# A change to a kernel

A Trainium2 kernel in raw Bass. Each change is traced through the code before it is run; then its result is given, and at the end why.

## The inputs

From the reference program:

~~~python
D_MODEL = 2048
BATCH = 1
SEQ = 256
DEPTH = 1
MIX_WIDTH = D_MODEL
RWKV_WIDTH = MIX_WIDTH // 2
RWKV_HEAD = 64
RWKV_HEADS = RWKV_WIDTH // RWKV_HEAD
DECAY_LORA = 64
AAA_LORA = 64
GATE_LORA = 160
RWKV_LN_EPS = 64e-5
ATT_WIDTH = MIX_WIDTH - RWKV_WIDTH
ATT_HEAD = 128
ATT_HEADS = ATT_WIDTH // ATT_HEAD
ATT_KV_HEADS = 2
IDX_HEADS = 16
IDX_HEAD = 64
TOPK_MAX = 256
Q_BLOCK = 128
ROPE_THETA = 500000.0
N_MEM = 256
CROSS_HEADS = 4
CROSS_HEAD = 128
D_FF = 4 * D_MODEL
NORM_EPS = 1e-5
RWKV_SPLITS = (RWKV_WIDTH, RWKV_WIDTH, RWKV_WIDTH, DECAY_LORA, AAA_LORA, GATE_LORA)
ATT_SPLITS = (ATT_WIDTH, ATT_KV_HEADS * ATT_HEAD, ATT_KV_HEADS * ATT_HEAD,
              IDX_HEADS * IDX_HEAD, IDX_HEAD, IDX_HEADS)
RWKV_COLS = sum(RWKV_SPLITS)
ATT_COLS = sum(ATT_SPLITS)
IN_COLS = RWKV_COLS + ATT_COLS
GRID_W = 64
CTX_LEN = 256
N_MIXERS = 3
N_MOD = 6
EPS = 1e-6
NEG_INF = -1e30
D_FF_2 = 5632
FFN_CONV = 3
CHUNK = 128
A_WIDTH = 2 * D_MODEL
A_GROUPS = 16
NA_HEADS = 16
def setup_inputs(seed=0):
    out = dict(first_inputs(seed))
    for name, value in second_inputs(seed + 1).items():
        if name != "x":
            out[name + "_2"] = value
    return out
def setup_inputs(seed=0):
    import zlib
    import numpy as np
    out = dict(_drawn_inputs(seed))
    spreads = {}
    factors = {'a0': 3.11,
     'k_k': 3.615,
     'lnx_w': 5.928,
     'lnx_b': 6.297,
     'norm_cross': 8.0,
     'norm_mem': 8.0,
     'norm_mlp': 7.546,
     'ffn_conv_b_2': 5.219}
    for name, (base, spread) in spreads.items():
        noise = np.random.default_rng([zlib.crc32(name.encode()), seed]).standard_normal(out[name].shape)
        drawn = base * np.exp(spread * noise) if base else spread * noise
        out[name] = jnp.asarray(drawn.astype(out[name].dtype))
    for name, factor in factors.items():
        out[name] = (out[name] * factor).astype(out[name].dtype)
    return out
~~~

## The kernel

This version passes the check below. Parts that the changes do not touch are left out, as marked.

~~~python
from contextlib import ExitStack
import numpy as np
import concourse.bass as bass
from concourse import mybir
F32 = mybir.dt.float32
F32R = mybir.dt.float32r
I32 = mybir.dt.int32
U8 = mybir.dt.uint8
ALU = mybir.AluOpType
ACT = mybir.ActivationFunctionType
AX_X = mybir.AxisListType.X
P = 128
T = 256
D = 2048
DC = D // P
RW = 1024
RWT = RW // P
CH = 64
# ... lines 19 to 25 left out
EPS_HEAD = 64e-5
# ... lines 27 to 34 left out
for _name, _w in [("spare", 24), ("norm_mix", DC), ("norm_cross", DC), ("norm_mem", DC), ("norm_mlp", DC), ("norm_final", DC),
                  ("norm_g0", DC), ("norm_g1", DC), ("final_g", DC), ("c", DC), ("ada_b", 96), ("g_v", AWC),
                  ("conv", FF2C * 8), ("mu", 27), ("w0", RWT), ("a0", RWT), ("k_k", RWT), ("k_a", RWT),
                  ("r_k", RWT), ("lnx_w", RWT), ("lnx_b", RWT), ("inv_freq", 2), ("i64", CH),
# ... lines 39 to 43 left out
T_LORA, T_QI, T_Q, T_KA, T_VA, T_K, T_R, T_V = 0, 3, 11, 19, 21, 23, 31, 39
# ... lines 45 to 48 left out
TW = T + 1
# ... lines 50 to 57 left out
    def wait(self, eng, g, i, name):
        eng.wait_ge(self.sems[g], len(self.names) * i + self.order(i).index(name) + 1)
    def done(self, ins, g, name):
        i, k = divmod(self.next[g], len(self.names))
        assert self.order(i)[k] == name, (self.order(i)[k], name)
        self.next[g] += 1
        ins.then_inc(self.sems[g], 1)
def make_mixers(nc, at, sem, A, K, e):
    proj, par, col, one, ps, ident, act_in = (e[x] for x in "proj par col one ps ident act_in".split())
    apart, preload = e["apart"], e["preload"]
    O1, O2, O3 = e["O_HI"], e["O_ACT"] + 16 * K, e["O_KV"]
    lanes = range(2)
# ... lines 70 to 72 left out
    OS = O2 + 11 * K + 640
# ... lines 74 to 76 left out
    def sets(name, shape, off, first):
        return [at(f"{name}{q}", shape, first[q] if q < 2 else OR + 12 * K + 9 * K * (q - 2) + off) for q in range(4)]
    ar = sets("ar", [P, 2, T], 0, (OA, OA + 2 * K))
    bk = sets("bk", [P, 2, T], 2 * K, (OA + 4 * K, OA + 6 * K))
    gg = sets("gg", [P, T], 5 * K, (O3 + 5 * K + 512, OS))
    bo = sets("bo", [P, T], 6 * K, (OS + K, OS + 2 * K))
    e1 = sets("e1", [P, 4, CH + 1], 7 * K, (O3 + 6 * K + 512, OS + 3 * K))
    rk = sets("rk", [P, 8], 7 * K + 1088, (e["O_HL"] + 9 * K + 768, e["O_HL"] + 9 * K + 800))
    W = 9 * K
    OP = OR + 36 * K
    def temps(name, shape, early, early_stride, late, late_stride):
        first, rest = lane(name + "_", shape, early, early_stride), lane(name, shape, late, late_stride)
        return [first, rest, rest, rest]
    tb = temps("tb", [P, 2, T], OT0, 6 * K, OP, W)
    kk = temps("kk", [P, T], OT0 + 2 * K, 6 * K, OP + 2 * K, W)
# ... lines 92 to 95 left out
    kq = temps("kq", [P, T], O2 + K, 4 * K, OP + 7 * K, W)
# ... lines 97 to 110 left out
    yq = lane("yq", [P, T], O2 + 9 * K + 512, K)
    rv = lane("rv", [P, 8], O2 + 11 * K + 512, 32)
    mk = at("mk", [P, 9, P], O3)
    blk = at("blk", [P, 2, P], O3 + 4 * K + 512)
    m_tri = mk[:, 0:1, :].to_broadcast([P, 4, P])
# ... lines 116 to 137 left out
    PD = steps("prep_d", "km kv kk cs k2 bp bo at b0 bk rt", "km kv cs k2 bp kk bo at b0 bk rt")
    PA = steps("prep_a", "kq gg root sg aa am e1 e2 ta tb tc", "kq root sg aa gg am e1 e2 ta tb tc")
    PT = steps("prep_t", "kn wa g rb bs tr")
    CD = steps("core_d", "l0 l1 x0 t0 x1 z1 x2 z2 x3 z3 x4 z4 x5 r2 mt1 mt2 n0 n1 n2 s2 s3")
    CA = steps("core_a", "ey zw c1 c2 c3 c4 c5 ac y1")
    CT = steps("core_t", "ll ln w p1 q1 p2 q2 p3 q3 p4 q4 p5 q5 au ry mn s1 s2 yy")
    YD = steps("tail_d", "yd ve vi yn yo yg lo")
    YA = steps("tail_a", "yq vr hi")
    YT = steps("tail_t", "va vb")
# ... lines 147 to 175 left out
    def loads(act):
        act.dma_start(blk[:, :, :], A["const"][:, C_BLK1:C_BLK1 + 2, :]).then_inc(mk_in, 16)
# ... lines 178 to 185 left out
    tiles = lambda n: (proj[:, T_R + n, 1:TW], proj[:, T_K + n, 1:TW], proj[:, T_V + n, 1:TW])
# ... lines 187 to 207 left out
    def gpsimd(pool, sum_squares):
# ... lines 209 to 220 left out
        pool.dma_start(posi[:, :], A["pos"].to_broadcast([P, T])).then_inc(pos_in, 16)
# ... lines 222 to 231 left out
        for q in (2, 3, 0, 1):
            link(pool.tensor_scalar(ang, tp[:, 2, :], col("inv_freq", q // 2), None, ALU.mult))
# ... lines 234 to 247 left out
        swap_halves("q1", T_Q + 2, "r3q")
        evacuated(5)
        swap_halves("q2", T_Q + 4, "q0q")
        swap_halves("q3", T_Q + 6, "q1q")
        evacuated(6)
        swap_halves("k0", T_KA, "q2q")
        ID.wait(pool, 0, 0, "a711")
        for b, (src, pre) in enumerate(((sc, "c"), (bias, "d"))):
            if b:
                JD.wait(pool, 0, 0, "bi")
            for tb in range(2):
                v = src[:, 0:P] if tb == 0 else src[:, P:384]
                JP.done(pool.affine_select(out=v, in_=v, pattern=[[-1, P * (tb + 1)]], compare_op=ALU.is_ge,
                                           fill=-1e30, base=P * tb, channel_multiplier=1), 0, f"{pre}{tb}")
        for k in range(8):
            HD.wait(pool, 0, 0, f"rc{k}")
            for b, name in enumerate("ab"):
                v = sm[k][:, 0:P] if b == 0 else sm[k][:, P:384]
                HP.done(pool.tensor_scalar(v, v, sx_[:, k, 2 + b:3 + b], None, ALU.mult), 0, f"n{name}{k}")
    BANKS = [dict(kn=lambda g: 2 * g, wa=lambda g: 2 * g + 1, g=lambda g: 2 * g, rb=lambda g: 4 + 2 * g, bs=lambda g: 2 * g,
                  tr=lambda g: 2 * g, tv=lambda g: 2 * g + 1),
             dict(kn=lambda g: 4 * g + 2, wa=lambda g: 4 * g + 3, g=lambda g: 4 * g + 2, rb=lambda g: 4 * g + 2,
# ... lines 270 to 279 stand in the diff
            if i:
                PT.wait(act, g, i - 1, "kn")
            PA.done(act.activation(kq[i][g][:, :], tiles(n)[1], ACT.Square, scale=col("k_k", n)), g, "kq")
    def gate_a(act, i):
        for g in lanes:
            PT.wait(act, g, i, "g")
            PA.done(act.activation(gg[2 * (i % 2) + g][:, :], bank(i, g, "g")[:, T:2 * T], ACT.Copy), g, "gg")
    def root_k_a(act, i):
        for g in lanes:
            q = 2 * (i % 2) + g
            PD.wait(act, g, i, "km")
            PA.done(act.activation(rk[q][:, 0:4], rk[q][:, 0:4], ACT.Sqrt), g, "root")
    def sigmoids_a(act, i):
        for g in lanes:
            n = 2 * i + g
            PT.wait(act, g, i, "wa")
            PA.done(act.activation(sg[i][g][:, :], bank(i, 0, "wa")[:, g * T:(g + 1) * T], ACT.Sigmoid, bias=col("w0", n)), g, "sg")
            PA.done(act.activation(aa[i][g][:, :], bank(i, 1, "wa")[:, g * T:(g + 1) * T], ACT.Sigmoid, bias=col("a0", n)), g, "aa")
    def key_gain_a(act, i):
        for g in lanes:
            n = 2 * i + g
            PA.wait(act, g, i, "aa")
            PA.done(act.activation(am[i][g][:, :], aa[i][g][:, :], ACT.Identity, scale=col("k_a", n), bias=omka[:, n:n + 1]),
                    g, "am")
    def decays_a(act, i):
        for g in lanes:
            q = 2 * (i % 2) + g
            PD.wait(act, g, i, "cs")
            PA.done(act.activation(e1[q][:, :, 1:CH + 1], chunks(cs[i][g][:, :]), ACT.Exp, scale=-C_HALF), g, "e1")
            PA.done(act.activation(e2[i][g][:, :], cs[i][g][:, :], ACT.Exp, scale=C_HALF), g, "e2")
    def turned_a(act, i):
        for g in lanes:
            PT.wait(act, g, i, "tr")
            PA.done(act.activation(aw[i][g][:, :, :, 0:CH], by_head(bank(i, g, "tr")[:, 0:T]), ACT.Copy), g, "ta")
            PA.done(act.activation(tm[i][g][:, 0, :, :], bank(i, g, "tr")[:, T:2 * T].rearrange("p (a b) -> p a b", a=2),
                                   ACT.Copy), g, "tb")
            PA.done(act.activation(tm[i][g][:, 1:3, :, :], bank(i, g, "tv").rearrange("p (a b c) -> p a b c", a=2, b=2),
# ... lines 317 to 323 left out
    def scalar(act, split_first):
# ... lines 325 to 327 left out
        def unit(i):
            for g in lanes:
                CA.done(act.activation(xx[g][:, :, :, :].rearrange("p a b c -> p (a b) c"),
                                       i64.unsqueeze(1).to_broadcast([P, 8, CH]), ACT.Copy), g, "ey")
        def applied_v(i):
            for g in lanes:
                CT.wait(act, g, i, "w")
                CA.done(act.activation(aw[i][g][:, :, :, CH:P], ps[:, 4 * g + 2, 0:T].rearrange("p (h b f) -> p h b f", h=2, b=2),
                                       ACT.Copy), g, "zw")
        def product(i, lv):
            for g in lanes:
                CT.wait(act, g, i, f"p{lv}")
                CA.done(act.activation(half(pp[g][:, :, :], lv, 0), packed(ps[:, 4 * g, 0:P], lv), ACT.Copy), g, f"c{lv}")
        def applied(i):
            for g in lanes:
                CT.wait(act, g, i, "au")
                CA.done(act.activation(pa[g][:, :, :, :], ps[:, 4 * g, :].rearrange("p (a b c) -> p a b c", a=2, b=2),
# ... lines 345 to 347 left out
            for g in lanes:
                CD.wait(act, g, i, "r2")
                CA.done(act.activation(swap(y1[g][:, :]), ps[:, 4 * g + 1:4 * g + 3, P:T].rearrange("p c (b t) -> p c b t", b=2),
                                       ACT.Copy), g, "y1")
        def variance(i):
            for g in lanes:
                YD.wait(act, g, i, "yd")
                YA.done(act.activation(yq[g][:, :], y1[g][:, :], ACT.Square), g, "yq")
# ... lines 356 to 358 left out
            for g in lanes:
                YD.wait(act, g, i, "ve")
                YA.done(act.activation(rv[g][:, 0:4], rv[g][:, 0:4], ACT.Sqrt), g, "vr")
        def high(i):
            for g in lanes:
                for z in lanes:
                    YD.wait(act, z, i, "yg")
                YA.done(act.activation(act_in[:, 2 * i + g, 0:T], yq[g][:, :], ACT.Copy), g, "hi")
# ... lines 367 to 479 left out
    def index_vector(dve, n):
        def d(name, ins, chain=False):
# ... lines 482 to 484 left out
        def rope(name, tile, cosine):
            x = proj[:, tile:tile + 2, 1:TW]
            g, landed = SWAPPED[name]
            table = lambda q: tab[:, q:q + 1, :].to_broadcast([P, 2, T])
# ... lines 489 to 492 left out
        def scaled_tables(k):
            d(f"tb{k}", dve.tensor_tensor(tab[:, 2 * k:2 * k + 2, :], tab[:, 2 * k:2 * k + 2, :],
                                          e["rmix"][:, :].unsqueeze(1).to_broadcast([P, 2, T]), ALU.mult), True)
        def add_scores(j):
            IA.wait(dve, 0, 0, f"rl{j}")
            for hd in range(2):
                for b in range(2):
                    s = slice(0, P) if b == 0 else slice(P, 384)
# ... lines 501 to 535 left out
        if n == 72:
            dve.wait_ge(mk_in, 32)
            dve.tensor_scalar(omka, col("k_a", 0, RWT), -1.0, 1.0, ALU.mult, ALU.add).then_inc(pre_d, 1)
# ... lines 539 to 558 left out
        def jd(name, ins, chain=False):
# ... lines 560 to 577 left out
    def index_tensor(pe, g, s):
        def scores(j):
            o = score_bank(j)
            for b in range(2):
                for hd in range(2):
                    q = slice(CH * hd, CH * hd + CH)
# ... lines 584 to 587 left out
        if (g, s) == (3, 5):
            evacuated(3)
            pe.wait_ge(pre_a, 3)
            for b in range(2):
                ins = pe.transpose(ps[:, 3, b * P:(b + 1) * P], proj[:, T_KI, 1 + b * P:1 + (b + 1) * P], ident[:, :])
# ... lines 593 to 623 left out
        if (g, s) == (7, 3):
            evacuated(7)
            for v in range(2):
                for b in range(2):
                    ins = pe.transpose(ps[:, 1, (2 * v + b) * P:(2 * v + b + 1) * P],
                                       proj[:, T_VA + v, 1 + b * P:1 + (b + 1) * P], ident[:, :])
# ... lines 630 to 635 left out
            evacuated(9)
            norm_k_t(pe, 0)
            lora_t(pe, 0)
            gate_t(pe, 0)
        if (g, s) == (10, 0):
            for z in lanes:
                PD.wait(pe, z, 0, "km")
                PA.wait(pe, z, 0, "aa")
        if (g, s) == (10, 3):
            evacuated(10)
            spread_k_t(pe, 0)
        if (g, s) == (11, 0):
            for z in lanes:
                PD.wait(pe, z, 0, "kk")
        if (g, s) == (11, 2):
            evacuated(11)
            bonus_t(pe, 0)
        if (g, s) == (11, 7):
            turn_t(pe, 0)
    def pd(dve, i, g, name, ins, chain=False):
        PD.done(ins, g, name)
# ... lines 657 to 678 stand in the diff
            pd(dve, i, g, "cs", dve.tensor_tensor_scan(cs[i][g][:, :], m_start, sg[i][g][:, :], 0.0, ALU.mult, ALU.add))
    def bonus_d(dve, i):
        for g in lanes:
            n = 2 * i + g
            PA.wait(dve, g, i, "am")
            pd(dve, i, g, "k2", dve.tensor_tensor(tb[i][g][:, 1, :], tiles(n)[1], am[i][g][:, :], ALU.mult), True)
            pd(dve, i, g, "bp", dve.scalar_tensor_tensor(bp[i][g][:, :], tiles(n)[0], col("r_k", n), tb[i][g][:, 1, :],
                                                    ALU.mult, ALU.mult))
    def bonus_v_d(dve, i):
        for g in lanes:
            PT.wait(dve, g, i, "bs")
            pd(dve, i, g, "bo", dve.tensor_tensor(bo[2 * (i % 2) + g][:, :], bank(i, g, "bs")[:, 0:T], tiles(2 * i + g)[2], ALU.mult))
    def decayed_d(dve, i, which=lanes):
        for g in which:
            q = 2 * (i % 2) + g
            PA.wait(dve, g, i, "e2")
            for c in range(2):
                ins = dve.scalar_tensor_tensor(chunks(ar[q][:, 0, :])[:, 1 - c:4:2, :], chunks(kk[i][g][:, :])[:, c:4:2, :], -1.0,
                                               e1[q][:, c:4:2, 0:CH], ALU.mult, ALU.mult)
            pd(dve, i, g, "at", ins)
            pd(dve, i, g, "b0", dve.tensor_tensor(tb[i][g][:, 0, :], kk[i][g][:, :], aa[i][g][:, :], ALU.mult))
    def grown_d(dve, i, which=lanes):
        for g in which:
            q = 2 * (i % 2) + g
            PD.wait(dve, g, i, "b0")
            pd(dve, i, g, "bk", dve.tensor_tensor(bk[q][:, :, :], tb[i][g][:, :, :], e2[i][g][:, :].unsqueeze(1).to_broadcast([P, 2, T]),
                                             ALU.mult))
            pd(dve, i, g, "rt", dve.tensor_tensor(chunks(ar[q][:, 1, :]), chunks(tiles(2 * i + g)[0]), e1[q][:, :, 1:CH + 1],
                                             ALU.mult))
    def vector(dve, split_first):
# ... lines 709 to 713 left out
        def cd(i, g, name, ins, chain=False):
# ... lines 715 to 722 left out
        def first(i):
            for g in lanes:
                CA.wait(dve, g, i, "ey")
                CT.wait(dve, g, i, "ln")
                for w, name in enumerate(("x0", "t0")):
                    cd(i, g, name, dve.copy_predicated(xx[g][:, w, :, w:CH:2].rearrange("p (h b) c -> p h b c", h=2),
                                                       mk[:, 1, w * CH + w:(w + 1) * CH:2].bitcast(I32).unsqueeze(1).unsqueeze(1)
                                                       .to_broadcast([P, 2, 2, CH // 2]),
                                                       ps[:, 4 * g:4 * g + 2, w * P:w * P + CH].rearrange("p h (b c) -> p h b c", b=2)))
        def doubled(i, lv):
            for w in range(2) if lv < 5 else (1,):
                for g in lanes:
                    if w == 0 or lv == 5:
                        CT.wait(dve, g, i, f"q{lv}")
                    cd(i, g, f"z{lv}" if w and lv < 5 else f"x{lv}", dve.copy_predicated(
                        half(xx[g][:, w, :, :], lv, w), level(lv, w).to_broadcast([P, 4, CH >> (lv + 1), 1 << lv]),
# ... lines 739 to 753 left out
            for c in (1, 2):
                if i < 3:
                    (decayed_d, grown_d)[c - 1](dve, i + 1, (1,))
                for g in lanes:
                    q = 2 * (i % 2) + g
                    CT.wait(dve, g, i, f"s{c}")
                    cd(i, g, f"s{c + 1}", dve.scalar_tensor_tensor(
                        st[g][:, c - 1, :], ps[:, 4 * g + 1, CH * (c - 1):CH * c], e1[q][:, c, CH:CH + 1],
                        nn[g][:, c, :], ALU.mult, ALU.add))
        def yd_(i, g, name, ins, chain=False):
            YD.done(ins, g, name)
            if chain:
                YD.wait(dve, g, i, name)
        def outputs(i):
            for g in lanes:
                CT.wait(dve, g, i, "yy")
                CA.wait(dve, g, i, "y1")
                yd_(i, g, "yd", dve.tensor_tensor(y1[g][:, CH:T], ps[:, 4 * g, CH:T], y1[g][:, CH:T], ALU.add))
            if i == 3:
                reciprocal(4)
                reciprocal(5)
                scaled(6)
# ... lines 776 to 782 stand in the diff
                yd_(i, g, "vi", dve.reciprocal(rv[g][:, 4:8], rv[g][:, 0:4]))
        def normed(i):
            for g in lanes:
                if i == 3 and g:
                    scaled(7)
# ... lines 788 to 795 stand in the diff
            for g in lanes:
                n = 2 * i + g
                YA.wait(dve, g, i, "hi")
                yd_(i, g, "lo", dve.tensor_tensor(act_in[:, n, T:2 * T], yq[g][:, :], act_in[:, n, 0:T].bitcast(F32),
                                                  ALU.subtract))
        def hd_(name, ins, chain=False):
            HD.done(ins, 0, name)
            if chain:
                HD.wait(dve, 0, 0, name)
        def scaled(k):
            HT.wait(dve, 0, 0, f"s{k}")
            hd_(f"sm{k}", dve.scalar_tensor_tensor(sm[k][:, :], ps[:, (2, 6, 3, 7)[k % 4], 0:384], ATT_SCALE, bias[:, :],
                                                   ALU.mult, ALU.add))
        def tops(k):
            HD.wait(dve, 0, 0, f"sm{k}")
            hd_(f"ma{k}", dve.tensor_reduce(sx_[:, k, 0:1], sm[k][:, 0:P], AX_X, ALU.max))
            hd_(f"mb{k}", dve.tensor_reduce(sx_[:, k, 1:2], sm[k][:, P:384], AX_X, ALU.max), True)
            hd_(f"ng{k}", dve.tensor_scalar(sx_[:, k, 0:2], sx_[:, k, 0:2], -1.0, None, ALU.mult))
        def maxima(k):
            scaled(k)
            tops(k)
        def reciprocal(k):
# ... lines 818 to 822 left out
        first(0)
        for i in range(4):
# ... lines 825 to 863 left out
            outputs(i)
            if more:
                masked(i + 1, 0)
            variance(i)
            if more:
                masked(i + 1, 1)
            inverse(i)
            if more:
                first(i + 1)
            else:
                tops(6)
            normed(i)
        for k in range(8):
            if k < 2:
                reciprocal(k + 6)
            if k == 1:
                low_part(3)
            if k == 5:
                split_first(0, 0)
            HA.wait(dve, 0, 0, f"h{k}")
            hd_(f"lo{k}", dve.tensor_tensor(act_in[:, 8 + k, T:2 * T], ps[:, 4 * (k % 2), 0:T],
# ... lines 885 to 899 stand in the diff
                YD.wait(pe, g, i - 2, "yn")
        for g in lanes:
            n, o = 2 * i + g, slice(g * T, (g + 1) * T)
            for k in range(2):
                r = rows(k)
                ins = pe.matmul(bank(i, k, "wa")[:, o], lwa(n, k)[r, :], lora_in(0)[r, :], start=True, stop=True)
            PT.done(ins, g, "wa")
    def gate_t(pe, i):
# ... lines 908 to 928 stand in the diff
            for z in lanes:
                PA.wait(pe, z, i, "aa")
            PT.done(pe.matmul(bank(i, g, "bs")[:, 0:T], blk[:, 0, :], bp[i][g][:, :], start=True, stop=True), g, "bs")
    def turn_t(pe, i, which=lanes):
        for g in which:
            q = 2 * (i % 2) + g
            if i:
                CA.wait(pe, g, i - 1, "y1")
                CD.wait(pe, g, i - 1, "n2")
            PD.wait(pe, g, i, "rt")
            for w, x in enumerate((ar[q], bk[q])):
                for b in range(2):
                    pe.transpose(bank(i, g, "tr")[:, (2 * w + b) * P:(2 * w + b + 1) * P], x[:, 0, b * P:(b + 1) * P],
                                 ident[:, :])
            for b in range(2):
                pe.transpose(bank(i, g, "tv")[:, b * P:(b + 1) * P], bk[q][:, 1, b * P:(b + 1) * P], ident[:, :])
                ins = pe.matmul(bank(i, g, "tv")[:, T + b * P:T + (b + 1) * P],
                                tiles(2 * i + g)[2][:, b * P:(b + 1) * P], blk[:, 1, :], start=True, stop=True)
            PT.done(ins, g, "tr")
    def tensor(pe):
        mm = pe.matmul
# ... lines 950 to 952 left out
        def unused(bank, n):
            for _ in range(n):
                mm(ps[:, bank, 384:512], blk[:, 0, :], blk[:, 0, :], start=True, stop=True)
        def chunk_products(i):
            for g in lanes:
                q = 2 * (i % 2) + g
                PA.wait(pe, g, i, "tc")
                if i == 0:
                    PA.wait(pe, 1, i, "tc")
# ... lines 962 to 965 left out
                for w, b, hd, cc in quads:
                    c = 2 * b + cc
                    o = (2 * w + b) * P
                    ins = mm(ps[rows(cc), 4 * g + 2 + hd, o:o + P], bk[q][rows(hd), w, CH * c:CH * c + CH],
                             av[rows(hd), c ^ 1:5 + c:4 + c - (c ^ 1), :], start=True, stop=True)
                CT.done(ins, g, "ll")
        def first(i):
            for g in lanes:
                q = 2 * (i % 2) + g
                if i:
                    YD.wait(pe, g, i - 1, "ve")
# ... lines 977 to 979 left out
                for turned, b, hd, cc in quads:
                    c = 2 * b + cc
                    o = P * turned + CH // 2 * b
                    n_, t_ = av[rows(hd), c ^ 1, :], bk[q][rows(hd), 0, CH * c:CH * c + CH]
                    ins = mm(ps[rows(cc ^ turned), 4 * g + hd, o:o + CH // 2], t_ if turned else n_,
                             n_[:, 1:CH:2] if turned else t_[:, 0:CH:2], start=True, stop=True)
                CT.done(ins, g, "ln")
        def applied_v(i):
            for g in lanes:
# ... lines 989 to 991 left out
                for u, (hd, b) in enumerate(four):
                    for cc in range(2):
                        ins = mm(ps[rows(1 - cc), 4 * g + 2, u * CH:(u + 1) * CH], lm[g][rows(cc), hd, 2 + b, 0:CH],
                                 tm[i][g][rows(cc), 2, b, CH * hd:CH * hd + CH], start=True, stop=True)
                CT.done(ins, g, "w")
        def product(i, lv):
            for g in lanes:
                CD.wait(pe, g, i, "t0" if lv == 1 else f"x{lv - 1}")
                for u, (hd, b) in enumerate(four):
                    for cc in range(2):
                        ins = mm(ps[rows(1 - cc), 4 * g, u * HC:(u + 1) * HC], lm[g][rows(cc), hd, b, 0:CH],
                                 half_of(xx[g][rows(cc), 0, u, :], lv, 0), start=True, stop=True)
                CT.done(ins, g, f"p{lv}")
        def doubled(i, lv):
            for g in lanes:
                CA.wait(pe, g, i, f"c{lv}")
                if lv > 1:
                    CD.wait(pe, g, i, f"z{lv - 1}")
                for u in range(4):
                    for cc in range(2):
                        k, f = rows(cc), rows(1 - cc)
                        if lv < 5:
                            mm(ps[k, 4 * g, T + u * HC:T + (u + 1) * HC], xx[g][f, 1, u, :], half_of(pp[g][f, u, :], lv, 0),
                               start=True, stop=True)
                        ins = mm(ps[f, 4 * g + 1, u * HC:(u + 1) * HC], pp[g][f, u, :], half_of(xx[g][f, 1, u, :], lv, 1),
                                 start=True, stop=True)
                CT.done(ins, g, f"q{lv}")
        def applied(i):
            for g in lanes:
                CD.wait(pe, g, i, "x5")
                CA.wait(pe, g, i, "zw")
                for u, (hd, b) in enumerate(four):
                    for cc in range(2):
                        f = rows(1 - cc)
                        ins = mm(ps[rows(cc), 4 * g, u * P:(u + 1) * P], xx[g][f, 1, u, :], aw[i][g][f, hd, b, :], start=True, stop=True)
                CT.done(ins, g, "au")
            for g in lanes:
                CA.wait(pe, g, i, "ac")
                if i < 3:
                    PD.wait(pe, g, i + 1, "bo")
                else:
                    HD.wait(pe, 0, 0, f"sm{4 + g}")
                for b in range(2):
                    o, y = slice(b * CH, b * CH + CH), slice(P + b * CH, P + b * CH + CH)
                    for step in range(3):
                        for hd in range(2):
                            for cc in range(2):
                                k, f, n = rows(cc), rows(hd), 4 * g + 1 + cc
                                if step == 0:
                                    mm(ps[f, n, o], pa[g][k, hd, b, 0:CH], lm[g][k, hd, b, CH:P], start=True, stop=True)
                                elif step == 1:
                                    mm(ps[f, n, y], pa[g][k, hd, b, CH:P], lm[g][k, hd, b, CH:P], start=True, stop=False)
                                else:
                                    ins = mm(ps[f, n, y], tm[i][g][k, 2, b, CH * hd:CH * hd + CH], lm[g][k, hd, 2 + b, CH:P],
                                             start=False, stop=True)
                CT.done(ins, g, "ry")
            for g in lanes:
                for step, c, hd in [(0, 1, 0), (0, 2, 0), (0, 1, 1), (0, 2, 1)] + [
                        (step, c, hd) for cs_ in ((0, 1), (2,)) for step in (1, 2) for hd in range(2) for c in cs_]:
                    o, b, f = rows(c % 2), c // 2, rows(hd)
                    bank, n_at = 4 * g + (0 if c == 1 else 3), (1, 1, 2)[c] * CH
                    if step == 0:
                        mm(ps[f, bank, 0:CH], pa[g][o, hd, b, 0:CH], tm[i][g][o, 0, b, f], start=True, stop=True)
                    elif step == 1:
                        mm(ps[f, bank, n_at:n_at + CH], tm[i][g][o, 0, b, f], pa[g][o, hd, b, CH:P], start=True, stop=False)
                    else:
                        ins = mm(ps[f, bank, n_at:n_at + CH], tm[i][g][o, 1, b, f], tm[i][g][o, 2, b, f], start=False, stop=True)
                CT.done(ins, g, "mn")
            for c in (1, 2):
                if c == 2 and i < 3:
                    turn_t(pe, i + 1, (0,))
                for g in lanes:
                    if i == 3 and (c, g) != (1, 0):
                        unused(2, 4)
                    CD.wait(pe, g, i, "n2" if c == 1 else "s2")
                    if c == 1:
                        CA.wait(pe, g, i, "y1")
                    for hd in range(2):
                        f = rows(hd)
                        s = nn[g][f, 0, :] if c == 1 else st[g][f, 0, :]
                        ins = mm(ps[f, 4 * g + 1, CH * (c - 1):CH * c], mt[g][f, c - 1, :], s, start=True, stop=True)
                    CT.done(ins, g, f"s{c}")
            for g in lanes:
                if i == 3 and g == 0:
                    unused(2, 4)
                CD.wait(pe, g, i, "s3")
                for hd in range(2):
                    f = rows(hd)
                    for c in range(1, 4):
                        s = nn[g][f, 0, :] if c == 1 else st[g][f, c - 2, :]
                        ins = mm(ps[f, 4 * g, CH * c:CH * c + CH], s, r2[g][f, CH * c:CH * c + CH], start=True, stop=True)
                CT.done(ins, g, "yy")
# ... lines 1084 to 1097 stand in the diff
            elif k < 4:
                YD.wait(pe, k - 2, 2, "yn")
            elif k < 6:
                HD.wait(pe, 0, 0, f"sm{k - 4}")
            else:
                CA.wait(pe, k % 2, 3, "y1")
                CD.wait(pe, k % 2, 3, "n2")
            for b in range(2):
                ins = mm(ps[:, (2, 6, 3, 7)[k % 4], b * P:b * P + P * (b + 1)], proj[:, T_Q + k, 1 + b * P:1 + (b + 1) * P],
                         proj[:, T_KA + k // 4, 1:1 + P * (b + 1)], start=True, stop=True)
            HT.done(ins, 0, f"s{k}")
        def turned_p(k):
            HP.wait(pe, 0, 0, f"nb{k}")
            if k >= 2:
                HA.wait(pe, 0, 0, f"pc{k - 2}")
            for b in range(3):
                ins = pe.transpose(ps[:, 4 * (k % 2) + 1, b * P:(b + 1) * P], sm[k][:, b * P:(b + 1) * P], ident[:, :])
            HT.done(ins, 0, f"pt{k}")
        chunk_products(0)
        first(0)
        for i in range(4):
            more = i < 3
# ... lines 1120 to 1164 left out
            if more:
                first(i + 1)
# ... lines 1167 to 1182 left out
def schedule(loop, iters, lens, split, evac, primed=0, ahead=None, aside=None, tail_first=False, early=None, first=None, firsts=3):
    S, R = sum(lens), RING + 1
    due, end = {}, 0
# ... lines 1186 to 1192 left out
    def body(i, last):
        for p in range(R, S + R):
# ... lines 1195 to 1201 left out
            if first and last and p == S:
                for k in range(firsts):
                    first(0, k)
# ... lines 1205 to 1248 left out
    def bank(self, g, t):
        return 4 * ((self.g0 + g) % 2) + t
def build(nc, A, out):
# ... lines 1252 to 1260 left out
    def at(name, shape, off, dt=F32, end=None):
# ... lines 1262 to 1270 left out
    O_TMP = O_PAR + (NPAR * 4 + 31) // 32 * 32
# ... lines 1272 to 1286 left out
    ident = at("ident", [P, P], O_TMP + 10 * K)
# ... lines 1288 to 1324 left out
    ps = ctx.enter_context(nc.psum_tensor("ps", [P, 8, 512], F32))
    def col(name, j=0, n=1):
        c = COL[name] + j
        return par[:, bass.ds(c, n)] if not isinstance(c, int) else par[:, c:c + n]
# ... lines 1329 to 1393 left out
    SPREADS = ["mix", "mlp"]
    spread_bank = {nm: 4 - 4 * (stat_bank[nm] // 4) + 1 for nm in SPREADS}
    stat_bank["mlp"] = L["mlp"].bank(1, 0)
    spread_bank["mlp"] = stat_bank["mlp"] + 2
    spread_bank["mix"] = stat_bank["mix"] + 2
# ... lines 1399 to 1409 left out
    mixer = make_mixers(nc, at, sem, A, K, dict(O_HI=O_HI, O_ACT=O_ACT, O_KV=O_KV, proj=proj, par=par,
                                                col=col, one=one, ps=ps, ident=ident, act_in=act_in, rmix=rmix, nt=nt,
                                                evac_done=evac_done, apart=apart, preload=preload, memx=memx, mem_in=mem_in, par_in=par_in,
                                                O_HL=O_TMP, O_P=O_P, O_RAW=O_RAW, O_ADA=O_ADA, xn_ready=xn_ready, sh_done=sh_done,
# ... lines 1414 to 1475 left out
    def cross_turned(pe, k):
# ... lines 1477 to 1479 left out
        for b in range(2):
            for m in range(2):
                ins = pe.transpose(ps[:, turned_bank(k), (2 * m + b) * P:(2 * m + b + 1) * P], sx[:, k, b, m * P:(m + 1) * P],
                                   ident[:, :])
# ... lines 1484 to 1503 left out
    def rstd_scalar(act):
# ... lines 1505 to 1509 left out
        for k in range(4):
            w = slice(4 * k, 4 * k + 4)
            act.activation(wsr[0][:, w, :], wst[:, w, :], ACT.Copy, scale=avs[:, 3, 0:1]).then_inc(w_scaled, 1)
    def rstd_vector(dve):
# ... lines 1514 to 1528 left out
        for k in range(4):
            w = slice(4 * k, 4 * k + 4)
            dve.tensor_scalar(wsr[1][:, w, :], wst[:, w, :], y[:, 1:2], None, ALU.mult).then_inc(v_scaled, 1)
    def shape(dve, k):
        for gr in range(4 * k, 4 * k + 4):
            dve.wait_ge(mixed, gr + 1)
            for q in range(2):
                dve.scalar_tensor_tensor(
                    vmix[:, 2 * gr + q, :].rearrange("p (n t) -> p n t", n=2),
                    ps[:, mix_bank(k) + gr % 4, q * T:(q + 1) * T].rearrange("p (n t) -> p n t", n=2),
                    col("g_v", 2 * gr + q), bsb[:, gr:gr + 1, :].to_broadcast([P, 2, P]), ALU.mult, ALU.add)\
# ... lines 1540 to 1557 left out
    def _(sp):
# ... lines 1559 to 1573 left out
        first = L["mix_out"].n0
# ... lines 1575 to 1586 left out
        sp.dma_start(ident[:, :], A["const"][:, C_ID, :]).then_inc(const_in, 16)
        mixer["early_swaps"](sp, stream)
        stream(28, first)
        mixer["sync"](sp)
        for r in range(RING):
            load(first + r, r)
# ... lines 1593 to 1602 left out
        stream(first + 4, mlp.n0 + 4)
# ... lines 1604 to 1616 left out
    def _(pool):
# ... lines 1618 to 1620 left out
        def sum_squares(nm):
# ... lines 1622 to 1626 left out
            for m in range(n0, SQ[nm][1] - (4 if nm == "mlp" else 0)):
# ... lines 1628 to 1631 left out
                acc, new, first = (ssm, sqm[:, q % 4, :], q == 0) if nm == "mem" else (ss, tt[:, q % 4, :], q == 0)
                if first:
# ... lines 1634 to 1644 left out
        def gains_in(k):
            pool.wait_ge(gate_in, k * GATE_IN + 16)
            pool.dma_start(gate_row[:, :, :].rearrange("p a f -> p (a f)"), gates[k:k + 1, :].to_broadcast([P, D])).then_inc(gate_in, 16)
# ... lines 1648 to 1655 left out
    def _(act):
# ... lines 1657 to 1751 left out
        for s in range(8):
            act.wait_ge(x_in[s], 16)
            for j in (2 * s, 2 * s + 1):
                act.activation(xn[:, j, 0:T], h[:, j, :], ACT.Identity, bias=zero[:, :], scale=col("norm_mix", j)).then_inc(xh_done, 1)
                if s == 0:
                    part = slice(512 * j, 512 * j + 512)
# ... lines 1758 to 1762 left out
        def previous(j):
# ... lines 1764 to 1767 left out
            r = slice(0, R_KI if j == T_KI else P)
            act.activation(tt[r, c % 4, :], proj[r, j, 0:T], ACT.Identity, bias=zero[r, :], scale=col("mu", mu_of(j))[r])\
# ... lines 1770 to 1798 left out
        act.dma_start(one(cbc[:, :, :]), A["crow"].to_broadcast([P, D])).then_inc(c_in, 16)
# ... lines 1800 to 1810 left out
        def cross_norm(i, p):
            if p == CROSS_AT:
                norm("cross")
            if 5 <= p <= 8:
                act.wait_ge(slot_used, L["k"].n0 + RING)
                for j in range(4 * (p - 5), 4 * (p - 4)):
                    act.wait_ge(h_sum, HS["mix_out"][0] + j + 1)
                    act.activation(act_in[:, j, 0:T], h[:, j, :], ACT.Identity, bias=zero[:, :], scale=col("norm_cross", j))\
# ... lines 1819 to 1852 left out
        def gained(i, p):
# ... lines 1854 to 1858 left out
            for j in range(j0, j0 + 4):
                act.wait_ge(evac_done, L["o"].tile(0, j // 4, j % 4) + 9)
                act.activation(xn[:, j, 0:T], h[:, j, :], ACT.Identity, bias=zero[:, :], scale=col("norm_mlp", j)).then_inc(xh_done, 1)
# ... lines 1862 to 1866 left out
        act.dma_start(nfrow[:, :, :].rearrange("p a f -> p (a f)"), A["nfrow"].to_broadcast([P, D])).then_inc(nf_in, 16)
# ... lines 1868 to 1942 left out
        def gate_beside(i, p):
            if (i, p) == (0, 17):
                act.wait_ge(ada_sum, 4 + 192)
                act.dma_start(fgrow[:, :, :].rearrange("p a f -> p (a f)"), A["fgrow"].to_broadcast([P, D])).then_inc(fg_in, 16)
# ... lines 1947 to 1952 left out
    def _(dve):
# ... lines 1954 to 1966 left out
        def sum_ada(n):
# ... lines 1968 to 1971 left out
            dve.tensor_tensor_reduce(ada_land[r], ada_land[r], cbc[:, half, :], 1.0,
                                     mod[:, q:q + 1] if half else col("ada_b", q), ALU.mult, ALU.add, mod[:, q:q + 1])\
# ... lines 1974 to 1981 left out
        def add(lin, i, g, t, dst, count=1):
# ... lines 1983 to 2041 left out
        def scale_of(nm):
            return ps[:, spread_bank[nm], 0:T]
# ... lines 2044 to 2153 left out
        for s in range(8):
            for j in (2 * s, 2 * s + 1):
                dve.wait_ge(xh_done, j + 1)
                dve.scalar_tensor_tensor(xn[:, j, T:2 * T], h[:, j, :], col("norm_mix", j), xn[:, j, 0:T].bitcast(F32),
# ... lines 2158 to 2161 left out
        def mixed(j):
            dve.wait_ge(mb_done, MIXED.index(j) + 1)
            r = slice(0, R_KI if j == T_KI else P)
            x = proj[r, j, 1:TW]
            dve.scalar_tensor_tensor(x, x, col("omu", mu_of(j))[r], tt[r, MIXED.index(j) % 4, :], ALU.mult, ALU.add)\
               .then_inc(sh_done, 1)
        def by_rstd(j):
            r = slice(0, R_KI if j == T_KI else P)
            dve.wait_ge(evac_done, j + 9)
            dve.tensor_tensor(proj[r, j, 1:TW], proj[r, j, 1:TW], rmix[r, :], ALU.mult).then_inc(times_r, 1)
        def norm_beside(n):
            if n == 8:
                dve.wait_ge(par_in, 16)
                dve.tensor_scalar(col("omu", 0, 27), col("mu", 0, 27), -1.0, 1.0, ALU.mult, ALU.add).then_inc(omu_done, 1)
# ... lines 2176 to 2205 left out
        def mem_norm(i, p):
# ... lines 2207 to 2209 left out
            if MEM_AT < p <= MEM_AT + DC:
                prepare("mem", memx, lambda j: col("norm_mem", j), None, [p - MEM_AT - 1])
        run("mix_out", lambda lin, i, g, t: residual("mix_out", i, 0)(g)(t), mem_norm)
        def cross_norm(i, p):
            if p == CROSS_AT:
                norm("cross", EPS_1)
            if 5 <= p <= 8:
                for j in range(4 * (p - 5), 4 * (p - 4)):
                    dve.wait_ge(xh_done, XP["cross"] + j + 1)
                    dve.scalar_tensor_tensor(act_in[:, j, T:2 * T], h[:, j, :], col("norm_cross", j), act_in[:, j, 0:T].bitcast(F32),
# ... lines 2220 to 2237 left out
        def gained(i, p):
# ... lines 2239 to 2243 left out
            for j in range(j0, j0 + 4):
                dve.wait_ge(xh_done, XP["mlp"] + j + 1)
                dve.scalar_tensor_tensor(xn[:, j, T:2 * T], h[:, j, :], col("norm_mlp", j), xn[:, j, 0:T].bitcast(F32),
# ... lines 2247 to 2264 left out
        def beside_mlp(i, p):
# ... lines 2266 to 2272 left out
            if (i, p) == (3, 40):
                modulation(64, 16, "g0")
                dve.tensor_tensor(nfg[:, :], mod[:, 96:96 + DC], col("norm_final", 0, DC), ALU.mult).then_inc(mod_done, 1)
        def modulation(n, gain, nm):
# ... lines 2277 to 2279 left out
            dve.scalar_tensor_tensor(mod[:, dst:dst + DC], mod[:, gain:gain + DC], 1.0, col("norm_" + nm, 0, DC),
# ... lines 2281 to 2356 left out
    def _(pe):
        pe.sem_inc(slot_used, RING)
        def group(lin, i, g, x, ready, aside=None, tiles=4):
# ... lines 2360 to 2366 left out
            def narrows(s):
                pe.wait_ge(lo_done, lin.slot(i, p0 + s) + 1 + RING)
                for c in range(2):
                    for t in range(tiles):
                        ins = narrow(s, c, t)
                ins.then_inc(slot_used, 1)
            for s in range(n - 1):
# ... lines 2374 to 2377 left out
                for c in range(2):
# ... lines 2379 to 2382 left out
                    for t in range(tiles):
# ... lines 2384 to 2400 left out
            for t in range(tiles):
# ... lines 2402 to 2405 left out
                if t < tiles - 1:
                    ins.then_inc(tile_done, 1 if t < tiles - 2 else 5 - tiles)
            ins.then_inc(slot_used, 1)
        def group_one_sum(lin, g, x):
            p0, n = lin.ends[g] - lin.lens[g], lin.lens[g]
            for s in range(n):
# ... lines 2412 to 2415 left out
                for t in range(4):
# ... lines 2417 to 2419 left out
                    for c in range(2):
                        kc, w = 2 * s + c, slice(c * 512 + t * P, c * 512 + (t + 1) * P)
# ... lines 2422 to 2427 left out
        def group_by_token(lin, i, g, x, ready=None, aside=None, late=1):
            p0, n = lin.ends[g] - lin.lens[g], lin.lens[g]
            def products(s, c, b):
                r, kc, w = (p0 + s) % RING, 2 * s + c, slice(c * 512, (c + 1) * 512)
# ... lines 2432 to 2462 left out
        def turn(nm, js):
            for j in js:
                if j < DC:
# ... lines 2466 to 2469 left out
                    for b in range(2):
                        ins = pe.transpose(turned_at(nm, j)[:, b * P:(b + 1) * P], xs[:, j, b, :], ident[:, :])
# ... lines 2472 to 2482 left out
        def stat(nm, after=None, parts=("ss", 12, 13, 14, 15)):
# ... lines 2484 to 2505 left out
        def spread(nm):
            b = spread_bank[nm]
            pe.wait_ge(rstd_done, RS[nm])
            for c in range(2):
                ins = pe.transpose(ps[:, b, c * P:(c + 1) * P], nt[:, 4, c:c + 1].to_broadcast([P, P]), ident[:, :])
            ins.then_inc(spread_done, 1)
        pe.wait_ge(cols_zero, 3)
        def warm(n, bank=stat_bank["mix"] + 2):
# ... lines 2514 to 2522 left out
        def beside_w_in(g, s):
# ... lines 2524 to 2526 left out
            if (g, s) == (2, 3):
                pe.wait_ge(evac_done, 8 + 4 * 2)
                pe.wait_ge(const_in, 16)
                spread("mix")
# ... lines 2531 to 2564 left out
        def mlp_norm(i):
            def f(g, s):
# ... lines 2567 to 2573 left out
                if (i, g, s) == (0, 0, 7):
                    spread("mlp")
                if (i, g, s) == (0, 1, 0):
                    pe.wait_ge(r_kept, 1)
                for k in range(2):
                    if (i, g, s) == (0, k + 1, 4):
                        pe.wait_ge(evac_done, 8 + 4 * (L["mlp"].g0 + k + 1))
                        for j in range(8 * k, 8 * k + 8):
                            for b in range(2):
                                o = (j % 2) * T + b * P
                                ins = pe.transpose(ps[:, L["mlp"].bank(k, j // 2 % 4), o:o + P], h[:, j, b * P:(b + 1) * P], ident[:, :])
# ... lines 2585 to 2601 left out
        for i in range(lin.iters):
            for g in range(2):
                first = i + g == 0
                group_by_token(lin, i, g, xn, (xn_ready, XP["g0"]) if first else None,
                               (lambda g, s: turn("g0", turns_before(s))) if first else None)
# ... lines 2607 to 2634 left out
def _slots(w, groups):
    rows = w.shape[0]
    outs = []
    for cols in groups:
        parts = [w[:, a:b] for a, b in cols]
        g = np.concatenate(parts, 1) if len(parts) > 1 else parts[0]
        assert g.shape[1] == 512, g.shape
        outs.append(g.reshape(rows // 256, 2, P, 512).transpose(0, 2, 1, 3).reshape(rows // 256, P, SLOT))
# ... lines 2643 to 2646 left out
def _arrays(x):
# ... lines 2648 to 2675 left out
    for name, key in [("norm_mix", "norm_mix"), ("norm_cross", "norm_cross"), ("norm_mem", "norm_mem"),
                      ("norm_mlp", "norm_mlp"), ("w0", "w_decay0"), ("a0", "a0"), ("k_k", "k_k"), ("k_a", "k_a"),
                      ("lnx_w", "lnx_w"), ("lnx_b", "lnx_b"), ("ada_b", "ada_b_2"), ("g_v", "a_g_v_2")]:
# ... lines 2679 to 2705 left out
    for hd in range(2):
# ... lines 2707 to 2721 left out
    tiles = lambda w: w.reshape(w.shape[0], RWT, P).transpose(1, 0, 2)
    lora[:, 0:64, 0] = tiles(f["w_decay_up"][0])
    lora[:, 64:128, 1] = tiles(f["a_up"][0])
    lora[:, :, 2] = tiles(f["g_up"][0][0:128])
    lora[:, 0:32, 3] = tiles(f["g_up"][0][128:160])
# ... lines 2727 to 2745 left out
~~~

## The check

Each version is built for the chip and then run in the instruction-level simulator with its race detector on. The run must end, and the outputs must be finite and agree with the reference within bounds. A version can fail by a data race, a semaphore race, a deadlock, NaN or inf, wrong values, a read of memory that it has not written, or a refusal by the build. The simulator fills memory that was never written with NaN and refuses most reads of bytes that still belong to an earlier tile. The race detector takes semaphore waits and drains, with what follows from them, as order. Queue order serves between TensorE's matmuls and transposes, except in the row-tile case below; on another engine it does not order a compute instruction's write after an earlier compute instruction's read, whatever the distance. It also counts as data races, when nothing orders them, two engines on one PSUM bank and 32-partition quadrant, reads included; two matmuls from different row tiles of one tiling mode into one bank and quadrant; and two Pool instructions in which different Q7 cores both read or both write the same 16 partitions, the cores being counted from each operand's start partition. A wait on an engine's compute instruction covers its earlier compute instructions. Most reads of SBUF or PSUM bytes last written under another tensor's name are refused, padding included.

## Change 1, to the kernel above

~~~diff
--- before.py
+++ after.py
@@ -270,10 +270,17 @@
                   bs=lambda g: 4 * g + 3, tr=lambda g: 4 * g + 2, tv=lambda g: 4 * g + 3)]
     def bank(i, g, what):
         return ps[:, BANKS[i > 0][what](g), :]
-    def spread_bank(i, g):
-        return ps[:, 4 * g + (3 if i < 3 else 2), 0:T]
-    def sums_of(i, g):
-        return bank(i, g, "kn")[:, 0:4]
+    pair = lambda first, step: [first, first + step]
+    KEY_SUMS = lambda i: pair(2, 4) if i else pair(0, 2)
+    KEY_SPREAD = lambda i: pair(2, 4) if i else pair(4, 2)
+    DEV_SUMS = lambda i, g: pair(4 * g, 1 if i < 3 else 2)
+    DEV_SPREAD = lambda i: pair(3 if i < 3 else 2, 4)
+    DEV_AT = 448
+    def over(banks, cols):
+        return ps[:, banks[0]:banks[1] + 1:banks[1] - banks[0], cols]
+    by_rows = lambda x: x.rearrange("p (b h) -> p h b", h=2)
+    by_half = lambda x: x.rearrange("p (b t c) -> p t b c", b=2, t=2)
+    spread_of = lambda banks, g: over(banks, slice(g * P, (g + 1) * P)).rearrange("p t (b c) -> p t b c", b=2)
     def squares_k_a(act, i):
         for g in lanes:
             n = 2 * i + g
@@ -657,22 +664,25 @@
         if chain:
             PD.wait(dve, g, i, name)
     def norm_k_d(dve, i):
+        for z in lanes:
+            PT.wait(dve, z, i, "kn")
+            if i == 0:
+                PA.wait(dve, z, i, "gg")
         for g in lanes:
-            PT.wait(dve, g, i, "kn")
-            if i == 0:
-                PA.wait(dve, g, i, "gg")
-            pd(dve, i, g, "km", dve.tensor_scalar(rk[2 * (i % 2) + g][:, 0:4], sums_of(i, g), 1e-24, None, ALU.max))
+            pd(dve, i, g, "km", dve.tensor_scalar(by_rows(rk[2 * (i % 2) + g][:, 0:4]),
+                                                  over(KEY_SUMS(i), slice(g * P, g * P + 2)), 1e-24, None, ALU.max))
     def inverse_k_d(dve, i):
         for g in lanes:
             q = 2 * (i % 2) + g
             PA.wait(dve, g, i, "root")
             pd(dve, i, g, "kv", dve.reciprocal(rk[q][:, 4:8], rk[q][:, 0:4]))
     def key_d(dve, i):
+        for z in lanes:
+            PT.wait(dve, z, i, "rb")
         for g in lanes:
             n = 2 * i + g
-            PT.wait(dve, g, i, "rb")
-            pd(dve, i, g, "kk", dve.scalar_tensor_tensor(kk[i][g][:, :], tiles(n)[1], col("k_k", n), bank(i, g, "rb")[:, 0:T],
-                                                    ALU.mult, ALU.mult))
+            pd(dve, i, g, "kk", dve.scalar_tensor_tensor(by_half(kk[i][g][:, :]), by_half(tiles(n)[1]), col("k_k", n),
+                                                         spread_of(KEY_SPREAD(i), g), ALU.mult, ALU.mult))
     def decay_sum_d(dve, i):
         for g in lanes:
             PA.wait(dve, g, i, "sg")
@@ -776,7 +786,8 @@
         def variance(i):
             for g in lanes:
                 YT.wait(dve, g, i, "va")
-                yd_(i, g, "ve", dve.tensor_scalar(rv[g][:, 0:4], ps[:, 4 * g, T:T + 4], 1.0 / CH, EPS_HEAD, ALU.mult, ALU.add))
+                yd_(i, g, "ve", dve.tensor_scalar(by_rows(rv[g][:, 0:4]), over(DEV_SUMS(i, g), slice(DEV_AT, DEV_AT + 2)),
+                                                  1.0 / CH, EPS_HEAD, ALU.mult, ALU.add))
         def inverse(i):
             for g in lanes:
                 YA.wait(dve, g, i, "vr")
@@ -788,8 +799,10 @@
                     tops(7)
                 n, q = 2 * i + g, 2 * (i % 2) + g
                 y = y1[g][:, :]
-                YT.wait(dve, g, i, "vb")
-                yd_(i, g, "yn", dve.scalar_tensor_tensor(y, y, col("lnx_w", n), spread_bank(i, g), ALU.mult, ALU.mult), True)
+                for z in lanes:
+                    YT.wait(dve, z, i, "vb")
+                yd_(i, g, "yn", dve.scalar_tensor_tensor(by_half(y), by_half(y), col("lnx_w", n), spread_of(DEV_SPREAD(i), g),
+                                                         ALU.mult, ALU.mult), True)
                 yd_(i, g, "yo", dve.scalar_tensor_tensor(y, y, col("lnx_b", n), bo[q][:, :], ALU.add, ALU.add), True)
                 yd_(i, g, "yg", dve.tensor_tensor(yq[g][:, :], y, gg[q][:, :], ALU.mult))
         def low_part(i):
@@ -885,15 +898,19 @@
                                             act_in[:, 8 + k, 0:T].bitcast(F32), ALU.subtract))
     lora_in = lambda q: proj[:, T_LORA + q, 1:TW]
     rows = lambda c: slice(CH * c, CH * c + CH)
+    quarters = [(b, hd, th) for b in range(2) for hd in range(2) for th in range(2)]
+    def head_sums(pe, banks, at_col, x):
+        for b, hd, th in quarters:
+            ins = pe.matmul(ps[rows(th), banks[hd], at_col + b:at_col + b + 1], x[rows(hd), b * P + th * CH:b * P + (th + 1) * CH],
+                            blk[rows(hd), 0, hd * CH:hd * CH + 1], start=True, stop=True)
+        return ins
     def norm_k_t(pe, i):
         for g in lanes:
             PA.wait(pe, g, i, "kq")
             if i:
-                CA.wait(pe, g, i - 1, "zw")
-            for b in range(2):
-                ins = pe.matmul(sums_of(i, g)[:, 2 * b:2 * b + 2], kq[i][g][:, b * P:(b + 1) * P], blk[:, 0, 0:P:CH],
-                         start=True, stop=True)
-            PT.done(ins, g, "kn")
+                for z in lanes:
+                    CA.wait(pe, z, i - 1, "zw")
+            PT.done(head_sums(pe, KEY_SUMS(i), g * P, kq[i][g]), g, "kn")
     def lora_t(pe, i):
         for g in lanes:
             if i > 1:
@@ -908,21 +925,23 @@
         for g in lanes:
             n = 2 * i + g
             if i:
-                PD.wait(pe, g, i, "km")
+                for z in lanes:
+                    PD.wait(pe, z, i, "km")
             pe.matmul(bank(i, g, "g")[:, T:2 * T], lwa(n, 2), lora_in(1), start=True, stop=False)
             PT.done(pe.matmul(bank(i, g, "g")[:, T:2 * T], lwa(n, 3), lora_in(2), start=False, stop=True), g, "g")
-    def spread(pe, out, x):
-        for b in range(2):
-            for hd in range(2):
-                ins = pe.matmul(out[rows(hd), b * P:(b + 1) * P], x[:, 2 * b + hd:2 * b + hd + 1].to_broadcast([P, CH]), ident[:, :],
-                         start=True, stop=True)
+    def spread(pe, banks, g, x):
+        for b, hd, th in quarters:
+            o = g * P + b * CH
+            ins = pe.matmul(ps[rows(hd), banks[th], o:o + CH], x[rows(th), 2 * b + hd:2 * b + hd + 1].to_broadcast([CH, CH]),
+                            ident[rows(th), th * CH:(th + 1) * CH], start=True, stop=True)
         return ins
     def spread_k_t(pe, i):
         for g in lanes:
             PD.wait(pe, g, i, "kv")
             if i:
-                PA.wait(pe, g, i, "gg")
-            PT.done(spread(pe, bank(i, g, "rb")[:, 0:T], rk[2 * (i % 2) + g][:, 4:8]), g, "rb")
+                for z in lanes:
+                    PA.wait(pe, z, i, "gg")
+            PT.done(spread(pe, KEY_SPREAD(i), g, rk[2 * (i % 2) + g][:, 4:8]), g, "rb")
     def bonus_t(pe, i):
         for g in lanes:
             PD.wait(pe, g, i, "bp")
@@ -1084,14 +1103,11 @@
         def variance(i):
             for g in lanes:
                 YA.wait(pe, g, i, "yq")
-                for b in range(2):
-                    ins = mm(ps[:, 4 * g, T + 2 * b:T + 2 * b + 2], yq[g][:, b * P:(b + 1) * P], blk[:, 0, 0:P:CH],
-                             start=True, stop=True)
-                YT.done(ins, g, "va")
+                YT.done(head_sums(pe, DEV_SUMS(i, g), DEV_AT, yq[g]), g, "va")
         def inverse(i):
             for g in lanes:
                 YD.wait(pe, g, i, "vi")
-                YT.done(spread(pe, spread_bank(i, g), rv[g][:, 4:8]), g, "vb")
+                YT.done(spread(pe, DEV_SPREAD(i), g, rv[g][:, 4:8]), g, "vb")
         def scores(k):
             if k < 2:
                 CA.wait(pe, k, 3, "zw")
~~~

### Trace

1. The diff in its order.
- `bank` helpers: `KEY_SUMS` is [0,2] for i=0, else [2,6]. `KEY_SPREAD` is [4,6] for i=0, else [2,6]. `DEV_SUMS` is [4g,4g+1] for i<3, else [4g,4g+2]. `DEV_SPREAD` is [3,7] for i<3, else [2,6]. `over`, `by_rows`, `by_half` and `spread_of` are views.
- `norm_k_d`, `key_d`: both lanes' `kn`, `gg` and `rb` are awaited, and two banks are read per instruction.
- `variance`, `normed` on VectorE: two-bank reads, column 448, both lanes' `vb`.
- `head_sums`, `norm_k_t`: 64x64 matmuls with one output column, and `zw` of both lanes.
- `gate_t`, `spread`, `spread_k_t`: both lanes' `km` and `gg`, 64-row spreads.
- PE `variance`, `inverse`: the new helpers. `scores` stands as context and is not altered.

2. Does `head_sums` give the old numbers? The contraction is over `rows(hd)`, the output partitions are `rows(th)`, the bank is `banks[hd]` and the column is `at_col+b`. The old right operand `blk[:, 0, 0:P:CH]` took columns 0 and 64. The new one takes `blk[0:64,0,0]` and `blk[64:128,0,64]`, the same ones. Partition th*64+c holds token b*128+th*64+c. `over` gives [p, hd, b], and `by_rows` sends it to column 2b+hd of `rk`. The values match.

3. Does the spread match? The output is on `rows(hd)`, bank `banks[th]`, columns g*128+b*64 to +63, taken from x[th*64+c, 2b+hd] by the identity's diagonal block. `spread_of` is [p,t,b,c], and `by_half` of a 256-wide row puts (t,b,c) at token b*128+t*64+c. All eight quarters are written, so the read meets no unwritten byte. Slices such as `2:7:4` give banks 2 and 6, and `3:8:4` gives 3 and 7.

4. Are the operands legal? Each VectorE instruction has one PSUM tensor input. The PSUM page says that a second would read as zeros; `key_d` and `yn` have one SBUF and one PSUM tensor. There are three free dims, and the vector page on operands speaks of three 3-D patterns. The matmul output lies in one bank, and its operands start at partition 0 or 64.

5. Do row tiles collide within the new code? In `head_sums` row tile hd always goes to `banks[hd]`, and in `spread` row tile th always goes to `banks[th]`, in both lanes. Within one call, one bank therefore meets one row tile. This closes within each call.

6. Unit 0. `kn` of both lanes writes banks 0 and 2, then the gate writes columns 256 to 511 of the same banks. ScalarE's `gg` waits `g`, which is behind both `kn` in TensorE order. VectorE's `km` now waits both `kn` and both `gg`, so it shares neither bank with ScalarE or TensorE. At (10,0) TensorE waits `km` of both lanes. `rb` in 4 and 6 follows `evacuated(10)`, and at (11,0) `PD.wait(pe, z, 0, "kk")` covers both readers. It closes.

7. Units 1 to 3, key side. `kn` into 2 and 6 follows `zw` of both lanes, so the earlier `w` matmuls of other row tiles have been read. The gate follows both `km`, the spread both `gg`, and `kk` both `rb`. The next TensorE writer of bank 2 is `ry` lane 0, which waits `bo` lane 0 of i+1. Bank 2 is now also read by `kk` lane 1. `key_d` runs both lanes before `bonus_v_d`, so `bo` lane 0 stands behind `kk` lane 1 and the wait covers it.

8. Deviation sums, i<3. Banks 4g and 4g+1, column 448. `va` waits `yq`, which is behind `yd`, behind `yy` and `y1`; `yy` is behind `s3`. Earlier readers and other row tiles are done. `first(i+1)` writes both banks after `YD.wait(pe, g, i - 1, "ve")`. This closes.

9. Deviation sums, i=3. Banks 4g and 4g+2. `unused(2, 4)` writes columns 384 to 511 of bank 2, column 448 included. The printed calls stand in the `s1`, `s2` and `yy` loops, before `va`. Whether another call falls between `va` and `ve` stands in left-out lines. No fault is shown.

10. Deviation spread, i<3, writing. Lane 0's `vb` now writes banks 3 and 7 after `vi` lane 0 only. VectorE runs `masked(i + 1, 0)`, `variance(i)` and `masked(i + 1, 1)` before `inverse(i)`, so `vi` lane 0 is behind the calls that take in the next chunk products, and behind `ve` of both lanes. It closes. For i=3 banks 2 and 6 have been left by `ry`, `y1` and `ve` in both lanes, by the same order.

11. Deviation spread, reading and release. `yn` of either lane now reads both bank 3 and bank 7. Who overwrites them next? `lora_t` of i>1 runs a whole loop of `YD.wait(pe, g, i - 2, "yn")` over both lanes before any matmul, so it closes. Unit 3 has no later lora; the writer after unit 2 is `scores`:
`elif k < 4: YD.wait(pe, k - 2, 2, "yn")`.
k=2 writes bank (2,6,3,7)[2] = 3 after `yn` lane 0 only. k=3 writes bank 7 after `yn` lane 1.
In the old code bank 3 belonged to lane 0 alone (`4 * g + 3`), so that wait was enough. Now `yn` lane 1 of unit 2 reads banks 3 and 7, and it stands behind lane 0's `yn`, `yo` and `yg` on VectorE. The k=2 wait does not cover it.

12. Does another edge order it? `scores(0)` and `scores(1)` wait `zw` of unit 3, which follows `w`, whose waits are left out. `product(3, 1)` waits `t0`, and VectorE's `first(3)` stands before `normed(2)`. Neither reaches `yn` lane 1. The first printed wait that does is `CD.wait(pe, g, i, "x1")` in `product(3, 2)`, since `x1` is issued after `normed(2)`. So `scores(2)` placed before `product(3, 2)` races with the read of bank 3, and placed after it is ordered. The place is in lines 1120 to 1164, left out. The presence of a `yn` wait fits an early place, where it would be needed, but does not prove it.

13. Could the new waits deadlock? `normed` lane 0 waits `vb` lane 1, and PE `inverse` needs only `vi` of both lanes, issued earlier. In unit 3 `scaled(7)` comes later, and its scores wait `y1` and `n2`. No cycle shows.

14. Weighing. Values, shapes and legality close. The riskiest place is bank 3 between `yn` lane 1 of unit 2 and `scores(2)`: the printed wait names lane 0 only, and no printed line orders the pair before `x1`. A second, weaker doubt is `unused` on bank 2. The forecast is a PSUM data race between TensorE and VectorE, with real doubt because the placement is unseen.

Verdict before the run: it fails with a data race (chance of passing: 45 in 100).

### Result

The version was refused by the build.

~~~text
AssertionError: scalar_tensor_tensor: in0 lowers to [[12079, 128], [64, 2], [128, 2], [1, 64]], which has 3 free dimensions of more than one element; the compiler back end takes at most two besides the partition dimension (contiguous dimensions merge: slice or rearrange the operand so that they do, or issue one scalar_tensor_tensor per outer index) (the compiler back end: "ScalarTensorTensor instruction requires 2D or 3D inputs")
  line 1226, in body: aside(i, p)
  line 2218, in beside_w_in: mixer["index_vector"](dve, 16 * i + p)
  line 555, in index_vector: key_d(dve, 0)
  line 684, in key_d: pd(dve, i, g, "kk", dve.scalar_tensor_tensor(by_half(kk[i][g][:, :]), by_half(tiles(n)[1]), col("k_k", n),
~~~

## Trying a fix

The message says that `in0` of `scalar_tensor_tensor` lowers to free dimensions [64, 2], [128, 2], [1, 64], and that at most two may exceed one element. The call is `kk` in `key_d`. `by_half` turns a row of 256 into (t, b, c) with steps 64, 128 and 1. In that order neither t and b nor b and c merge, so three dimensions remain. Step 4 took three free dimensions as legal. The line that set this off is the `kk` call; `yn` in `normed` has the same form. Bank `banks[th]` forces the half outermost, so a repair needs one instruction per half, with the semaphore step on the second. Separately, as step 11 found, `scores(2)` waits lane 0's `yn` while lane 1's also reads bank 3; lane 1's `yn` covers both.

~~~diff
--- before.py
+++ after.py
@@ -682,6 +682,8 @@
         for g in lanes:
             n = 2 * i + g
-            pd(dve, i, g, "kk", dve.scalar_tensor_tensor(by_half(kk[i][g][:, :]), by_half(tiles(n)[1]), col("k_k", n),
-                                                         spread_of(KEY_SPREAD(i), g), ALU.mult, ALU.mult))
+            for th in range(2):
+                ins = dve.scalar_tensor_tensor(by_half(kk[i][g][:, :])[:, th, :, :], by_half(tiles(n)[1])[:, th, :, :], col("k_k", n),
+                                               spread_of(KEY_SPREAD(i), g)[:, th, :, :], ALU.mult, ALU.mult)
+            pd(dve, i, g, "kk", ins)
     def decay_sum_d(dve, i):
         for g in lanes:
@@ -802,6 +804,8 @@
                 for z in lanes:
                     YT.wait(dve, z, i, "vb")
-                yd_(i, g, "yn", dve.scalar_tensor_tensor(by_half(y), by_half(y), col("lnx_w", n), spread_of(DEV_SPREAD(i), g),
-                                                         ALU.mult, ALU.mult), True)
+                for th in range(2):
+                    ins = dve.scalar_tensor_tensor(by_half(y)[:, th, :, :], by_half(y)[:, th, :, :], col("lnx_w", n),
+                                                   spread_of(DEV_SPREAD(i), g)[:, th, :, :], ALU.mult, ALU.mult)
+                yd_(i, g, "yn", ins, True)
                 yd_(i, g, "yo", dve.scalar_tensor_tensor(y, y, col("lnx_b", n), bo[q][:, :], ALU.add, ALU.add), True)
                 yd_(i, g, "yg", dve.tensor_tensor(yq[g][:, :], y, gg[q][:, :], ALU.mult))
@@ -1113,5 +1117,5 @@
                 CA.wait(pe, k, 3, "zw")
             elif k < 4:
-                YD.wait(pe, k - 2, 2, "yn")
+                YD.wait(pe, 1, 2, "yn")
             elif k < 6:
                 HD.wait(pe, 0, 0, f"sm{k - 4}")
~~~

Each half leaves two free dimensions in SBUF, (b, c) with steps 128 and 1, and one contiguous run of 128 in PSUM. The halves are disjoint, and a wait on the second covers the first, so counts stay as they were. The new wait of `scores` cannot hang: lane 1's `yn` follows lane 0's and needs only `vb`. The remaining risk is bank 2 in unit 3, where an `unused` call in the left-out lines could meet `ve` or `yn`. Chance of passing: 66 in 100.

The patched version passed the check.

The run confirms that one `scalar_tensor_tensor` per half is accepted, for `kk` and `yn`; it was not run on a chip. This cures the fault and keeps the two-bank layout. "Forces the half outermost" is too strong: one instruction per b would also stay within two free dimensions. The `scores` hunk rests on left-out placement; untested alone, it is unproven, may over-order, and holds `scores(2)` until lane 1's `yn`.

## Why change 1 failed

The deciding rule comes from the build's message: a dimension merges with its neighbour only where the two are contiguous, and this instruction takes at most two free dimensions of more than one element after merging. Before the change `kk` and `yn` passed plain rows, such as `tiles(n)[1]` and `bank(i, g, "rb")[:, 0:T]`, each one contiguous run. The PSUM view was within the limit even after the change, since its b and c merge inside a bank.

On a chip. The build refuses this version, so no program exists and nothing reaches a chip.

The trace in hindsight. Step 4 went wrong: "There are three free dims, and the vector page on operands speaks of three 3-D patterns." It counted the dimensions of the SBUF views rightly, then took three free dimensions as legal for `scalar_tensor_tensor`. In the message's "2D or 3D inputs" the partition dimension is one of them.

The printed kernel gave a hint: `decayed_d` issues its `scalar_tensor_tensor` inside `for c in range(2)` with slices such as `[:, 1 - c:4:2, :]`, which keeps each operand at two free dimensions. Step 14's "Values, shapes and legality close" repeats the error.

The race forecast in step 14 was not what stopped this version: the build refused it before any race could be looked for. The patched version also changes the wait in `scores`, so its pass does not decide whether the order of steps 11 and 12 was already there. The weaker doubt of step 9, `unused` on bank 2, is not borne out: the patched version keeps those banks and passed. Step 13's finding of no deadlock agrees with that pass.

To carry over. When a rearranged view is handed to `scalar_tensor_tensor`, write out its [step, count] pairs, merge contiguous neighbours and count what is left: more than two free dimensions of more than one element are refused, and swapping an outer and inner block index can undo a merge.
